# A change to a kernel

A Trainium2 kernel in Tile. Each change is traced through the code before it is run; then its result is given, and at the end why.

## The inputs

From the reference program:

~~~python
D_MODEL = 1024
BATCH = 1
SEQ = 512
DEPTH = 2
EPS_RMS = 1e-6
EPS_LN = 1e-5
W_CONV = D_MODEL
CONV_K = 31
W_POOL = D_MODEL
POOL_WINDOWS = (2, 4, 8, 16)
POOL_GROUPS = len(POOL_WINDOWS)
POOL_GW = W_POOL // POOL_GROUPS
W_EVEN_IN = 3 * W_CONV + 2 * W_POOL
W_EVEN_MIX = W_CONV + W_POOL
LRU_HEADS = 12
LRU_HD = 128
W_LRU = LRU_HEADS * LRU_HD
LRU_CONV_K = 4
LRU_C = 8.0
N_EVEN = (DEPTH + 1) // 2
N_ODD = DEPTH // 2
N_A_LAYERS = DEPTH // 2
N_B_LAYERS = DEPTH - N_A_LAYERS
SSM_GROUP = 16
SSM_GROUPS = D_MODEL // SSM_GROUP
SSM_STATE = 64
SSM_CHUNK = 128
DT_MIN = 1e-3
DT_MAX = 1e-1
HEAD_DIM = 64
N_HEADS = D_MODEL // HEAD_DIM
N_KV_HEADS = N_HEADS // 4
GQA_GROUP = N_HEADS // N_KV_HEADS
WINDOW = 128
ATTN_BLOCK = 128
ROPE_THETA = 500000.0
ROT_DIM = HEAD_DIM // 4
D_FF = 4 * D_MODEL
PLE_DIM = 256
RMS_EPS = 1e-6
NEG_INF = -1e30
_drawn_inputs = setup_inputs
def setup_inputs(seed=0):
    out = dict(first_inputs(seed))
    for name, value in second_inputs(seed + 1).items():
        if name != "x":
            out[name + "_2"] = value
    return out
def setup_inputs(seed=0):
    import zlib
    import numpy as np
    out = dict(_drawn_inputs(seed))
    spreads = {}
    factors = {'norm_even': 4.147,
     'conv_a_b': 8.0,
     'ln_a_g': 8.0,
     'ln_a_b': 8.0,
     'pool_b': 8.0,
     'norm_odd': 6.184,
     'b_rg': 8.0,
     'b_ig': 8.0,
     'norm_mix_2': 6.611,
     'ssm_lambda_re_2': 64.0,
     'ssm_log_dt_2': 2.714,
     'ssm_b_re_2': 3.684,
     'ssm_b_im_2': 3.704,
     'ssm_c_re_2': 3.753,
     'ssm_c_im_2': 3.718,
     'kv_norm_2': 8.0,
     'attn_sinks_2': 24.665,
     'norm_ple_2': 8.0,
     'norm_final_2': 7.99}
    for name, (base, spread) in spreads.items():
        noise = np.random.default_rng([zlib.crc32(name.encode()), seed]).standard_normal(out[name].shape)
        drawn = base * np.exp(spread * noise) if base else spread * noise
        out[name] = __import__('jax').numpy.asarray(drawn.astype(out[name].dtype))
    for name, factor in factors.items():
        out[name] = (out[name] * factor).astype(out[name].dtype)
    return out
~~~

## The kernel

This version passes the check below. Parts that the changes do not touch are left out, as marked.

~~~python
from contextlib import ExitStack, contextmanager, nullcontext
import numpy as np
import concourse.bass as bass
import concourse.tile as tile
from concourse import mybir
F32 = mybir.dt.float32
F32R = mybir.dt.float32r
I32 = mybir.dt.int32
BF16 = mybir.dt.bfloat16
AF = mybir.ActivationFunctionType
ALU = mybir.AluOpType
PSUM = bass.MemoryType.PSUM
T = 512
D = 1024
KC = 31
def pack_w(w):
    k, n = w.shape
    return np.ascontiguousarray(w.reshape(k // 128, 128, n // 128, 128).transpose(2, 1, 0, 3)).reshape(n // 128, 128, k)
def group_w(w):
    n, p, k = w.shape
    c = 1024 // k
    return np.ascontiguousarray(w.reshape(n // c, c, p, k).transpose(0, 2, 1, 3)).reshape(n // c, p, 1024)
def cols(v):
    return np.ascontiguousarray(v.reshape(-1, 128).T)
class Vecs:
    def __init__(self):
        self.parts, self.at, self.n = [], {}, 0
    def add(self, name, a):
        self.at[name] = (self.n, a.shape[1])
        self.parts.append(a)
        self.n += a.shape[1]
    def array(self):
        return np.ascontiguousarray(np.concatenate(self.parts, axis=1))
PF = np.arange(1024).reshape(8, 8, 16).transpose(0, 2, 1).reshape(-1)
PT = np.arange(512).reshape(64, 8).T.reshape(-1)
QH = np.array([[(2 * kp) * 4 + i, (2 * kp + 1) * 4 + i] for kp in range(2) for i in range(4)]).reshape(-1)
QP = (QH[:, None] * 64 + np.arange(64)[None]).reshape(-1)
def gcols(v):
    return cols(v[PF])
def pair_n(a):
    r = a.reshape((32, 2, 64) + a.shape[2:])
    r = np.moveaxis(r, 0, 2)
    return np.ascontiguousarray(r).reshape((128, 32) + a.shape[2:])
def host_layout(i):
    f = {}
    f["xT"] = np.ascontiguousarray(i["x"][0].T[PF]).reshape(8, 128, T)
    f["w_in_even"] = pack_w(i["w_in_even"][0][PF])
    f["pool_w"] = group_w(np.stack([pack_w(i["pool_w"][0, g]) for g in range(4)]).reshape(8, 128, 256))
    f["w_out_even"] = pack_w(i["w_out_even"][0][:, PF])
    f["w_in_odd"] = pack_w(i["w_in_odd"][0][PF])
    f["w_rig"] = np.stack([i["w_rg"][0], i["w_ig"][0]], axis=2).reshape(12, 128, 256)
    f["w_out_odd"] = pack_w(i["w_out_odd"][0][:, PF])
    f["pT"] = np.stack([i["p_2"][0, 0][PT].T.reshape(2, 128, T), i["p_2"][1, 0].T.reshape(2, 128, T)])
    f["w_proj"] = np.stack([group_w(pack_w(i["w_ple_proj_2"][l][:, PF])) for l in range(2)])
    f["w_gate"] = np.stack([pack_w(i["w_ple_gate_2"][l][PF][:, PF]) for l in range(2)])
    f["w_up"] = np.stack([pack_w(i["w_up_2"][l][PF]) for l in range(2)])
    f["w_down"] = np.stack([pack_w(i["w_down_2"][l][:, PF]) for l in range(2)])
    g = i["ssm_w_glu_2"][0][PF]
    f["w_glu"] = pack_w(np.concatenate([g[:, :1024][:, PF], g[:, 1024:][:, PF]], axis=1))
    f["w_k"] = pack_w(i["w_k_2"][PF])
    f["w_v"] = np.ascontiguousarray(i["w_v_2"][PF].reshape(2, 4, 128, 256).transpose(0, 2, 1, 3)).reshape(2, 128, 1024)
    f["w_q"] = pack_w(i["w_q_2"][0][PF][:, QP])
    f["w_o"] = np.stack([group_w(pack_w(i["w_o_2"][0][QP[:512]][:, PF])), group_w(pack_w(i["w_o_2"][0][QP[512:]][:, PF]))])
    b = lambda n: pair_n(i[n][0]).reshape(128, 8, 64).transpose(1, 0, 2)
    c = lambda n: pair_n(i[n][0].transpose(0, 2, 1)).reshape(128, 8, 64).transpose(1, 0, 2)
    g = lambda a: np.repeat(a.reshape(32, 2, 1, 16), 64, axis=2).reshape(8, 4, 128, 16).transpose(0, 2, 1, 3).reshape(8, 128, 64)
    f["bc"] = np.ascontiguousarray(np.concatenate([b("ssm_b_re_2"), b("ssm_b_im_2"), c("ssm_c_re_2"), c("ssm_c_im_2"),
                                                   g(i["final_norm"]), g(i["norm_mix_2"][0])], axis=2))
    v = Vecs()
    v.add("g_even", gcols(i["norm_even"][0]))
    v.add("conv_a_w", np.ascontiguousarray(i["conv_a_w"][0].reshape(KC, 8, 128).transpose(2, 1, 0)).reshape(128, 8 * KC))
    v.add("conv_a_b", cols(i["conv_a_b"][0]))
    v.add("ln_g", cols(i["ln_a_g"][0]))
    v.add("ln_b", cols(i["ln_a_b"][0]))
    v.add("pool_b", cols(i["pool_b"][0]))
    v.add("pool_scale", cols(i["pool_scale"][0]))
    v.add("g_odd", gcols(i["norm_odd"][0]))
    v.add("conv_c_w", np.ascontiguousarray(i["conv_c_w"][0].reshape(4, 12, 128).transpose(2, 1, 0)).reshape(128, 48))
    v.add("conv_c_b", cols(i["conv_c_b"][0]))
    v.add("b_rg", cols(i["b_rg"][0]))
    v.add("b_ig", cols(i["b_ig"][0]))
    v.add("lam", cols(i["lru_lambda"][0]))
    v.add("log_dt", np.repeat(i["ssm_log_dt_2"][0].reshape(32, 2).T, 64, axis=0))
    v.add("lam_re", pair_n(i["ssm_lambda_re_2"][0]))
    v.add("lam_im", pair_n(i["ssm_lambda_im_2"][0]))
    v.add("d", cols(i["ssm_d_2"][0]))
    v.add("g_fin1", gcols(i["final_norm"]))
    v.add("g_fin1_d", cols(i["final_norm"]))
    v.add("g_mix0_d", cols(i["norm_mix_2"][0]))
    for l in range(2):
        v.add(f"g_mix{l}", gcols(i["norm_mix_2"][l]))
# ... lines 92 to 94 left out
    v.add("g_fin2", gcols(i["norm_final_2"]))
    v.add("sinks", np.repeat(i["attn_sinks_2"][0][QH].reshape(1, 16), 128, axis=0))
    f["vecs"] = v.array()
    c = Vecs()
    c.add("ident", np.eye(128, dtype=np.float32))
    fix = np.zeros((128, 30), np.float32)
    o = 0
    for w in (2, 4, 8, 16):
        fix[:, o:o + w] = w / np.minimum(np.arange(1, w + 1), w).astype(np.float32)
        o += w
    c.add("fix", fix)
    c.add("eye16", np.tile(np.eye(16, dtype=np.float32), (8, 1)))
    c.add("chunk", np.repeat(np.arange(64, dtype=np.float32)[None], 128, axis=0))
    c.add("half", np.repeat(np.repeat(np.eye(2, dtype=np.float32)[::-1], 64, axis=0), 16, axis=1))
    c.add("not0", np.repeat((np.arange(64) > 0).astype(np.float32)[None], 128, axis=0))
    f["consts"] = c.array()
    inv = np.float32(500000.0) ** (-np.arange(0, 16, 2, dtype=np.float32) / np.float32(16))
    ang = np.arange(T, dtype=np.float32)[None, :] * inv[:, None].astype(np.float32)
    cs, sn = np.cos(ang, dtype=np.float32), np.sin(ang, dtype=np.float32)
    ct, st = np.ones((2, 64, T), np.float32), np.zeros((2, 64, T), np.float32)
    ct[:, 0:8], ct[:, 8:16], st[:, 0:8], st[:, 8:16] = cs, cs, -sn, sn
    f["rope"] = np.stack([ct.reshape(128, T), st.reshape(128, T)])
    qi = np.arange(128)[:, None] + 128
    kj = np.arange(256)[None, :]
    band = (kj <= qi) & (qi - kj < 128)
    mask = np.where(band, 0.0, -1e30).astype(np.float32)
    first = np.where(kj <= qi - 128, 0.0, -1e30).astype(np.float32)
    f["mask"] = np.concatenate([mask, first], axis=1)
    return f, v.at, c.at
class Kern:
    LOOK = 3
    X0, X1, WARM, EARLY, EAGER = 0, (0, 1), 24, 0, 2
    SMALLP, BN = 3000, 0
    NACT, CACT = range(8), range(0, 8, 2)
    LNC, LNS = (6, 3), (7, 2)
    YA, LNP, SQB, TS = 3, 2, 3, (8, 0, 0)
    SQX, EPOS = (0, 2, 5), (0, 4)
    BOOST = 400
    on_pool = frozenset(range(107))
    def __init__(self, ctx, tc, I, O, vat, cat):
        self.tc, self.nc, self.I, self.O = tc, tc.nc, I, O
        self.vat, self.cat = vat, cat
        P = lambda name, bufs, **k: ctx.enter_context(tc.tile_pool(name=name, bufs=bufs, **k))
        self.p_const = P("const", 1)
        self.p_raw = P("raw", 2)
        self.p_hi = P("whi", 3)
        self.p_lo = P("wlo", 3)
        self.p_h = P("h", 10)
        self.p_xg = P("xg", 16)
        self.p_s = P("small", 4)
        self.ps_st = P("stats", 1, space=PSUM)
        self.dram = P("dram", 1, space=bass.MemoryType.DRAM)
        self.chunks, self.prepped, self.next_prep, self.next_get = [], {}, 0, 0
    _uid = 0
    def uid(self):
        Kern._uid += 1
        return Kern._uid
    @contextmanager
    def phase(self, sq=("sq", 2), accs=1, **banks):
        u = self.uid()
        with self.tc.tile_pool(name=f"ps{u}", bufs=1, space=PSUM, reuse_waits="tile") as self.ps:
            with self.tc.tile_pool(name=f"l{u}", bufs=1, reuse_waits="tile") as self.p_l:
                self.banks, self.sq, self.accs = banks, sq, accs
                yield
    def H(self, name="h"):
        return self.p_h.tile([128, T], F32, tag="h", name=name)
    p_m = None
    def L(self, tag, bufs=1, dt=F32, shape=(128, T)):
        p = self.p_m if self.p_m and tag in ("acc", "sq", "rs") else self.p_l
        return p.tile(list(shape), dt, tag=tag, name=tag, bufs=bufs)
    def X(self):
        return [self.p_xg.tile([128, T], F32R, tag="xg", name="xg") for _ in range(2)]
    def LR(self, tag, bufs):
        return [self.L(tag, bufs, F32R) for _ in range(2)]
    def bank(self, tag="mm"):
        if tag == "st":
            return self.ps_st.tile([128, T], F32, tag="st", name="st")
        return self.ps.tile([128, T], F32, tag=tag, name=tag, bufs=self.banks[tag])
    def V(self, name, j=0, n=1):
        o, w = self.vat[name]
        return self.vecs[:, o + j:o + j + n]
    def act(self, out, in_, func, scale=1.0, bias=0.0):
        self.nc.scalar.activation(out=out, in_=in_, func=func, scale=scale, bias=bias)
    def tt(self, out, a, b, op, eng=None):
        (eng or self.nc.vector).tensor_tensor(out=out, in0=a, in1=b, op=op)
    def mul(self, out, a, b, eng=None):
        self.tt(out, a, b, ALU.mult, eng)
    def add(self, out, a, b, eng=None):
        self.tt(out, a, b, ALU.add, eng)
    def sub(self, out, a, b, eng=None):
        self.tt(out, a, b, ALU.subtract, eng)
    def stt(self, out, a, s, b, op0, op1):
        self.nc.vector.scalar_tensor_tensor(out=out, in0=a, scalar=s, in1=b, op0=op0, op1=op1)
    def ts(self, out, a, s1, op0, s2=None, op1=None, eng=None):
        (eng or self.nc.vector).tensor_scalar(out=out, in0=a, scalar1=s1, scalar2=s2, op0=op0, **({} if op1 is None else {"op1": op1}))
    def after(self, engine=mybir.EngineType.PE):
        return self.tc.issue_after([i for i in self.nc.cur_bb.bb.instructions if i.engine == engine][-1])
    def later(self, n):
        return self.tc.high_priority(offset=-n)
    def queue_w(self, ap, kt, tag=None):
        self.chunks.append((ap, kt, tag))
    def prep(self, n, tags=None):
# ... lines 197 to 201 left out
        with self.tc.high_priority(offset=self.BOOST if n > 3 else 0):
            raw = self.p_raw.tile([128, 1024], F32, tag="raw", name="raw")
            nc.sync.dma_start(out=raw[:, :w], in_=ap)
            hi = self.L(*tags[0], F32R, (128, m)) if tags else self.p_hi.tile([128, 1024], F32R, tag="hi", name="hi")
            self.act(hi[:, :w], raw[:, :w], AF.Copy)
            lo = self.L(*tags[1], F32R, (128, m)) if tags else self.p_lo.tile([128, 1024], F32R, tag="lo", name="lo")
            self.sub(lo[:, :w], raw[:, :w], hi.bitcast(F32)[:, :w], nc.gpsimd if n in self.on_pool else None)
        self.prepped[n] = (hi, lo)
    def get_w(self):
        n = self.next_get
        self.next_get += 1
        while self.next_prep <= min(n + self.LOOK, len(self.chunks) - 1, self.hold - 1):
            self.prep(self.next_prep)
            self.next_prep += 1
        return self.prepped.pop(n)
    def mm3(self, out, w, wk, x, start, stop):
        hi, lo = w
        xh, xl = x
        sl = slice(wk * 128, wk * 128 + 128)
        mm = self.nc.tensor.matmul
        mm(out, hi[:, sl], xh, start=start, stop=False)
        mm(out, hi[:, sl], xl, start=False, stop=False)
        mm(out, lo[:, sl], xh, start=False, stop=stop)
    def split(self, x, tiles, g=None):
        hi, lo = tiles
        if g is None:
            self.act(hi, x, AF.Copy)
            self.sub(lo, x, hi.bitcast(F32))
        else:
            self.act(hi, x, AF.Copy, scale=g)
            self.stt(lo, x, g, hi.bitcast(F32), ALU.mult, ALU.subtract)
        return hi, lo
    def mtile(self, xs, tag="mm", o=None):
        o = self.bank(tag) if o is None else o
        w = self.get_w()
        for k, x in enumerate(xs):
            self.mm3(o, w, k, x, k == 0, k == len(xs) - 1)
        return o
    def square_sum(self, hs, g=None, eng=None):
        acc = self.L("acc", self.accs)
        first = None
        for k, h in enumerate(hs):
            q = self.L(*self.sq)
            if eng:
                self.mul(q, h, h, eng)
            else:
                self.act(q, h, AF.Square, scale=1.0 if g is None else self.V(g, k))
            if k == 0:
                first = q
# ... lines 251 to 253 left out
    def sums(self, hs, w):
        n = w.shape[-1]
        st = self.bank("st")
        for k, h in enumerate(hs):
            q = self.p_xg.tile([128, T], F32, tag="xg", name="sq")
            self.act(q, h, AF.Square)
            for b in range(4):
                self.nc.tensor.matmul(st[:, b * n:b * n + n], q[:, b * 128:b * 128 + 128], w[:, k], start=k + b == 0, stop=k == 7 and b == 3)
        return st[:, 0:4 * n]
    def columns(self, acc, st, o):
        with self.tc.high_priority(offset=1500):
            for b in range(4):
                self.nc.tensor.matmul(st[:, o + b:o + b + 1], acc[:, b * 128:b * 128 + 128], self.ones[:, 0:1], start=True, stop=True)
    def rsqrt_col(self, v):
        w = v.shape[-1]
        s = self.p_s.tile([128, 16], F32, tag="rs", name="rs_s")
        y, e = s[:, 0:w], s[:, w:2 * w]
        with self.tc.high_priority(offset=1500):
            self.ts(y.bitcast(I32), v.bitcast(I32), -0.5, ALU.mult, float(0x5F3759DF), ALU.add)
            for _ in range(3):
                self.stt(e, y, -0.5, y, ALU.mult, ALU.mult)
                self.mul(e, e, v)
                self.stt(y, e, 1.5, y, ALU.add, ALU.mult)
        return y
    def rms_col(self, acc, eps=1e-6, tag="st"):
        st = self.bank(tag)
        self.columns(acc, st, 0)
        v = self.p_s.tile([128, 4], F32, tag="v", name="v_s")
        with self.tc.high_priority(offset=1500):
            self.ts(v, st[:, 0:4], 1.0 / D, ALU.mult, eps, ALU.add)
        return self.rsqrt_col(v)
    def spread_bank(self, d, tag="st"):
        with self.tc.high_priority(offset=1500):
            bc = self.bank(tag)
            for b in range(4):
                self.nc.tensor.matmul(bc[:, 128 * b:128 * b + 128], d[:, b:b + 1].to_broadcast([128, 128]), self.ident, start=True, stop=True)
        return bc
    def spread(self, d, bufs=1, tag="st"):
        out = self.L("rs", bufs)
        self.act(out, self.spread_bank(d, tag), AF.Copy)
        return out
    def rstd(self, hs, tag="st"):
        return self.spread(self.rms_col(self.square_sum(hs), tag=tag), tag=tag)
    def consts(self):
        nc = self.nc
        self.vecs = self.p_const.tile([128, self.I["vecs"].shape[1]], F32, name="vecs")
        nc.sync.dma_start(out=self.vecs, in_=self.I["vecs"])
        ct = self.p_const.tile([128, self.I["consts"].shape[1]], F32, name="ctile")
        nc.scalar.dma_start(out=ct, in_=self.I["consts"])
        C = lambda n: ct[:, self.cat[n][0]:self.cat[n][0] + self.cat[n][1]]
        self.ident, self.fix, self.eye16, self.chunk, self.not0 = (C(n) for n in ("ident", "fix", "eye16", "chunk", "not0"))
        self.half = C("half")
        self.halfpi = self.p_const.tile([128, 1], F32, name="halfpi")
        nc.gpsimd.memset(self.halfpi, 1.5707963267948966)
        self.ones = self.p_const.tile([128, 128], F32, name="ones")
        nc.vector.memset(self.ones, 1.0)
        o = self.bank("st")
        for _ in range(self.WARM):
            nc.tensor.matmul(o[:, 0:128], self.ones, self.ones, start=True, stop=True)
        warm = self.p_const.tile([128, 1], F32, name="warm")
        self.act(warm, self.halfpi, AF.Silu)
        self.tab, self.U, self.acc12 = [], [], []
    def load_x(self, ps=None):
        h = []
        for k in range(8):
            if ps is not None and k == self.X0:
                ps += self.proj_in(1, "big", 16)
            t = self.H("h")
            self.nc.sync.dma_start(out=t, in_=self.I["xT"][k])
            h.append(t)
            for _ in range(self.X1.count(k)):
                self.prep(self.next_prep)
                self.next_prep += 1
        return h
    def even(self, h, behind_norm, extra, tables):
        nc = self.nc
        hw = self.L("hw", 1, F32, (128, 8 * KC))
        self.ts(hw, self.V("conv_a_w", 0, 8 * KC), 0.5, ALU.mult)
        xu, acc = [], None
        for k in range(8):
            q = self.L("b", 9)
            if k in self.SQX:
                self.mul(q, h[k], h[k], nc.gpsimd)
            else:
                self.act(q, h[k], AF.Square)
            xu.append(self.split(h[k], self.LR("big", 16), self.V("g_even", k)))
            if k == 0:
                acc = q
# ... lines 342 to 344 left out
        first = [self.bank() for _ in range(4)]
        ws = [self.get_w() for _ in range(2)]
        for k in range(8):
            for o, w in zip(first, ws):
                self.mm3(o, w, k, xu[k], k == 0, k == 7)
        def more(i, ks):
            for k in ks:
                with self.after():
                    self.mm3(first[i], ws[i], k, xu[k], k == 0, k == 7)
        ws += [self.get_w() for _ in range(2)]
        more(2, range(self.EPOS[0]))
        st = self.bank("st")
        with self.after():
            self.columns(acc, st, 0)
        v = self.p_s.tile([128, 4], F32, tag="v", name="v_s")
        with self.tc.high_priority(offset=1500):
            self.ts(v, st[:, 0:4], 1.0 / D, ALU.mult, 1e-6, ALU.add)
        if self.BN == 0:
            behind_norm()
# ... lines 364 to 366 left out
        more(2, range(self.EPOS[0], self.EPOS[1]))
        with self.after():
            rb = self.spread_bank(rc)
        rs = self.L("rs")
        with self.tc.high_priority(offset=1500):
            self.act(rs, rb, AF.Copy)
        more(2, range(self.EPOS[1], 8))
        more(3, range(8))
        xg = []
        for k in range(8):
            n = self.L("pl", 3)
            self.stt(n, h[k], self.V("g_even", k), rs, ALU.mult, ALU.mult)
            xg.append(self.split(n, self.X()))
        us = []
        for c in range(8):
            th = self.L("th", 2)
            u = self.L("b", 9)
            if c < self.EAGER:
                pv, pg = first[2 * c:2 * c + 2]
                self.mul(th, pg, rs)
                pg = th
                self.mul(u, pv, rs)
                pv = u
            else:
                pv = self.mtile(xg)
                pg = self.mtile(xg)
            self.act(th, pg, AF.Tanh, scale=0.5)
            self.stt(u, th, 1.0, pv, ALU.add, ALU.mult)
            us.append(u)
            if c == self.EAGER - 1:
                if self.BN == 2:
                    behind_norm()
                extra()
        csum = None
        with self.later(4000):
            for c in range(0, 8, 2):
                cs = (c, c + 1)
                ps = [self.bank("cv") for _ in cs]
                for j in range(KC - 2, -1, -1):
                    s = KC - 1 - j
                    for q, y in zip(cs, ps):
                        w = hw[:, q * KC + j:q * KC + j + 1]
                        if s == 1:
                            self.act(y[:, 1:], us[q][:, :T - 1], AF.Identity, scale=w, bias=self.V("conv_a_b", q))
                            self.act(y[:, 0:1], self.ones[:, 0:1], AF.Copy, scale=self.V("conv_a_b", q))
                        else:
                            self.stt(y[:, s:], us[q][:, :T - s], w, y[:, s:], ALU.mult, ALU.add)
                for q, y in zip(cs, ps):
                    self.stt(us[q], us[q], hw[:, q * KC + KC - 1:q * KC + KC], y, ALU.mult, ALU.add)
                    if q == 1:
                        csum = self.L("b", 9)
                        self.add(csum, us[0], us[1])
                    elif q > 1:
                        self.add(csum, csum, us[q])
        conv = us
        yb, ds = [], {}
        def pooled(g):
            w = 2 << g
            ds[g] = []
            for c in range(2):
                pb = self.mtile(xg)
                v = self.L("v", 2)
                self.act(v, pb, AF.Copy)
                cur, sh = v, 1
                while sh < w:
                    n = self.L("pl", 3)
                    nc.scalar.copy(out=n[:, :sh], in_=cur[:, :sh])
                    self.add(n[:, sh:], cur[:, sh:], cur[:, :T - sh])
                    cur, sh = n, sh * 2
                o = w - 2
                self.mul(cur[:, :w], cur[:, :w], self.fix[:, o:o + w])
                self.stt(v, cur, 1.0 / w, v, ALU.mult, ALU.subtract)
                ds[g].append(self.split(v, self.LR("d", 6)))
        pooled(0)
        for g in range(4):
# ... lines 442 to 444 left out
            for c in range(2):
                pg = self.mtile(xg)
                sg = self.L("gt", 3)
                self.act(sg, pg, AF.Silu)
                gates.append(sg)
            if g % 2 == 0:
                pw = self.get_w()
            for c in range(2):
                op = self.bank()
                for k in range(2):
                    self.mm3(op, pw, (g % 2) * 4 + c * 2 + k, ds[g][k], k == 0, k == 1)
                t = gates[c]
                self.stt(t, op, self.V("pool_b", 2 * g + c), t, ALU.add, ALU.mult)
                yb.append(self.split(t, self.LR("big", 16), self.V("pool_scale", 2 * g + c)))
        mu = self.bank("st")
        nc.tensor.matmul(mu, self.ones, csum, start=True, stop=True)
        qs = []
        for c in range(9):
            if c < 8:
                with self.after(mybir.EngineType.DVE) if c else nullcontext():
                    self.stt(conv[c], mu, -1.0 / D, conv[c], ALU.mult, ALU.add)
                q = self.L("sq", self.SQB)
                self.act(q, conv[c], AF.Square)
                qs.append(q)
            if c == 2:
                acc = self.L("acc")
            if c > 1:
                with self.after(mybir.EngineType.DVE):
                    self.add(acc, acc if c > 2 else qs[0], qs[c - 1])
        for m in range(8):
            o = self.mtile(yb)
            self.add(h[m], o, h[m])
        ga, ya = [], []
        for c in range(8):
            pg, w = self.bank(), self.get_w()
            for k in range(8):
                if (c, k) == self.LNC:
                    with self.after():
                        rc = self.rms_col(acc, 1e-5)
                    tables(1)
                if (c, k) == self.LNS:
                    with self.after():
                        lrs = self.spread(rc)
                with self.after() if self.LNC <= (c, k) <= self.LNS else nullcontext():
                    self.mm3(pg, w, k, xg[k], k == 0, k == 7)
            g = self.L("big", 16)
            self.act(g, pg, AF.Silu)
            ga.append(g)
        def normed(c):
            self.mul(conv[c], conv[c], lrs)
            self.act(conv[c], conv[c], AF.Silu, scale=self.V("ln_g", c), bias=self.V("ln_b", c))
        def gated(c):
            self.mul(conv[c], conv[c], ga[c])
        def halved(c):
            ya.append(self.split(conv[c], self.LR("big", 16)))
        for c in range(10 + self.LNP):
            for f, k in ((normed, c), (gated, c - self.LNP), (halved, c - self.LNP - 1)):
                if 0 <= k < 8:
                    with self.after(mybir.EngineType.DVE) if c else nullcontext():
                        f(k)
        tables(2)
        n = self.YA
        ws, os = [self.get_w() for _ in range(n)], [self.bank() for _ in range(n)]
        for k in range(8):
            for o, w in zip(os, ws):
                self.mm3(o, w, k, ya[k], k == 0, k == 7)
        for m in range(8):
            o = os[m] if m < n else self.mtile(ya)
            self.add(h[m], o, h[m])
        return h
    def queue_even(self):
        I = self.I
# ... lines 517 to 531 left out
    G, LAG, XR = 2, 3, 2
    ODD_MS = (range(0, 7), range(7, 8))
    LRU = 300
    def queue_odd(self):
        I = self.I
        for n in range(-self.LAG, 12):
            if n + self.LAG < 12:
                self.queue_w(I["w_in_odd"][n + self.LAG], 8)
            if n >= 0:
                self.queue_w(I["w_rig"][n], 2, "wr")
                self.queue_w(I["w_in_odd"][12 + n], 8)
        for ms in self.ODD_MS:
            for q in range(2):
                for m in ms:
                    self.queue_w(I["w_out_odd"][m][:, 768 * q:768 * q + 768], 6)
    def odd(self, h):
        nc = self.nc
        xg = [self.split(h[k], self.X(), self.V("g_odd", k)) for k in range(8)]
        acc = self.square_sum(h)
        rs = None
        ysp = []
        heads = {}
        G = self.G
        for n in range(-self.LAG, 12):
            if n + self.LAG < 12:
                n += self.LAG
                px = self.mtile(xg)
                if rs is None:
                    rs = self.spread(self.rms_col(acc))
                xr = self.L("xr", self.XR)
                self.mul(xr, px, rs)
                xc = self.L("xc", 2 + self.LAG)
                self.act(xc, xr, AF.Identity, scale=self.V("conv_c_w", 4 * n + 3), bias=self.V("conv_c_b", n))
                for j in range(3):
                    s = 3 - j
                    self.stt(xc[:, s:], xr[:, :T - s], self.V("conv_c_w", 4 * n + j), xc[:, s:], ALU.mult, ALU.add)
                heads[n] = xc, self.split(xc, self.LR("xs", 2 + 2 * self.LAG))
                n -= self.LAG
            if n < 0:
# ... lines 571 to 576 left out
            if n % G == 0:
                grp = [self.L(t, 2, F32, (128, G, T)) for t in ("x", "i", "gt")]
            x, i, gt = (t[:, n % G] for t in grp)
            self.act(x, pr, AF.Sigmoid, bias=self.V("b_rg", n))
            self.act(i, pi, AF.Sigmoid, bias=self.V("b_ig", n))
            self.ts(x, x, self.sp4[:, n:n + 1], ALU.mult, 0.0, ALU.add, eng=nc.gpsimd)
            self.mul(i, i, xc, nc.gpsimd)
            pg = self.mtile(xg, "yp")
            self.mul(gt, pg, rs)
            if n % G == G - 1:
                with self.later(self.LRU):
                    ysp += self.lru(*grp)
        out = [None] * 8
# ... lines 590 to 598 left out
        return out
    def lru(self, x, i, gt):
        nc = self.nc
        e, u = (self.L(t, 1, F32, (128, self.G, T)) for t in "eu")
        self.act(u, gt, AF.Tanh, scale=0.5)
        self.stt(gt, u, 1.0, gt, ALU.add, ALU.mult)
        self.act(u, x, AF.Tanh)
        self.act(e, x, AF.Exp, scale=-2.0)
        self.act(x, u, AF.Sqrt)
        self.ts(e, e, 0.5, ALU.mult, 0.5, ALU.add, eng=nc.gpsimd)
        self.stt(u, u, 1.0, e, ALU.add, ALU.mult)
        self.stt(u, u, 2.0, e, ALU.subtract, ALU.mult)
        self.stt(x, u, -2.0, x, ALU.mult, ALU.mult)
        self.mul(x, x, i)
        self.ts(u, u, -2.0, ALU.mult, -1.0, ALU.add, eng=nc.gpsimd)
        ys = []
        for k in range(self.G):
            y = e[:, k]
            nc.vector.tensor_tensor_scan(out=y, data0=u[:, k], data1=x[:, k], initial=0.0, op0=ALU.mult, op1=ALU.add)
            self.stt(y, y, 0.5, gt[:, k], ALU.mult, ALU.mult)
            ys.append(self.split(y, self.LR("y", 24)))
        return ys
    def odd_out(self, m, o, h):
        n = self.H("h3")
        v = lambda a: a.rearrange("p (c s) -> p s c", s=8)
        self.add(n.rearrange("p (s c) -> p s c", s=8), v(o), v(h))
        if len(self.tab):
            r = self.L("xc", 2 + self.LAG)
            self.act(r.rearrange("p (s c) -> p s c", s=8), n.rearrange("p (s c) -> p s c", s=8)[:, ::-1], AF.Copy)
            du = self.dram.tile([128, T], F32, name=f"du{m}")
            self.nc.gpsimd.dma_start(out=du.rearrange("(s h) (g c) -> h g s c", s=8, g=8).rearrange("h g s c -> (h g) s c"),
                                     in_=r.rearrange("p (s c) -> p s c", s=8))
            U = self.p_xg.tile([128, 8, 64], F32, tag="xg", name="U")
            self.nc.gpsimd.dma_start(out=U.rearrange("p g c -> p (g c)"), in_=du)
            self.U.append(U)
            for k, g in enumerate((1.0, self.V("g_fin1", m))):
                q = self.L(*(self.sq if m else ("acc", 2)))
                self.act(q, n, AF.Square, scale=g)
                if m == 0:
                    self.acc12.append(q)
# ... lines 639 to 641 left out
    def exp_small(self, x, w, P, out=None):
        nc = self.nc
        k, r, p = P("xs_k"), P("xs_r"), P("xs_p")
        self.ts(k, x, 1.4426950408889634, ALU.mult, 126.0, ALU.min)
        self.ts(k, k, -126.0, ALU.max, 12582912.0, ALU.add)
        self.ts(k, k, -12582912.0, ALU.add)
        self.stt(r, k, -0.693359375, x, ALU.mult, ALU.add)
        self.stt(r, k, 2.12194440054690583e-4, r, ALU.mult, ALU.add)
        self.ts(p, r, 1.0 / 5040, ALU.mult)
        for c in (1 / 720, 1 / 120, 1 / 24, 1 / 6, 0.5, 1.0):
            self.stt(p, p, c, r, ALU.add, ALU.mult)
        self.ts(k, k, 127.0, ALU.add, 8388608.0, ALU.mult)
        ki = P("xs_i", I32)
        nc.vector.tensor_copy(out=ki, in_=k)
# ... lines 656 to 658 left out
    def odd_vectors(self):
        P = lambda nm, dt=F32: self.L("sv_" + nm, 1, dt, (128, 12))
        lam = self.V("lam", 0, 12)
        na, u, s, z, p, q = P("na"), P("su"), P("ss"), P("sz"), P("sp"), P("sq")
        self.act(na, lam, AF.Abs)
        self.ts(na, na, -1.0, ALU.mult)
# ... lines 665 to 675 left out
        C = lambda nm, w: self.p_const.tile([128, w], F32, name=nm)
# ... lines 677 to 688 left out
        src = x
# ... lines 690 to 695 left out
    def table_small(self):
        nc = self.nc
        P = lambda n, dt=F32: self.L("ts_" + n, 1, dt, (128, 32))
# ... lines 699 to 704 left out
        th = P("th")
        self.mul(th, lim, dt)
        r = self.reduce_angle(th, 32, None, "sa")
        sn, cs, sh, ab = P("sn"), P("cs"), P("sh"), P("ab")
        with self.tc.high_priority(offset=1500):
# ... lines 710 to 747 left out
        m8, th8 = self.p_const.tile([128, 32], F32, name="m8"), P("th8")
# ... lines 749 to 755 left out
    SHARED, OWN, HOT, TLATE = 4, 8, 9000, 8000
    def tables(self, small):
        nc = self.nc
        Q = lambda n, w, bufs=1: self.L("tq_" + n, bufs, F32, (128, w))
# ... lines 760 to 769 left out
        for ft in range(8):
            eng = nc.gpsimd if ft < self.OWN else nc.vector
            eng2 = nc.gpsimd if ft < self.SHARED else nc.vector
            tS, tO, tM, tR = (self.dram.tile([p, w], F32, name=f"{n}{ft}")
# ... lines 774 to 785 left out
            for q in range(2):
# ... lines 787 to 813 left out
                F = lambda n, b=1: Q(n, 256, b).rearrange("p (a j h) -> p a j h", a=2, j=8)
                def cmul(out, a, b, c, d, op, eng):
                    u = F("u" if eng is nc.gpsimd else "u2")
                    self.tt(out, a, b, ALU.mult, eng)
                    self.tt(u, c, d, ALU.mult, eng)
                    self.tt(out, out, u, op, eng)
# ... lines 820 to 872 left out
    def proj_in(self, l, tag, bufs):
        ps = []
        for k in range(2):
            t = self.L(tag, bufs)
            self.nc.sync.dma_start(out=t, in_=self.I["pT"][l, k])
            ps.append(t)
        return ps
    def proj(self, l, ps, tag, bufs, out_tag, out_bufs):
        xs = [self.split(t, self.LR(tag, bufs)) for t in ps]
        out = self.dram.tile([8, 128, T], F32, name=f"proj{l}")
        w = []
        def block(m):
            if m % 4 == 0:
                w.append(self.get_w())
            o = self.bank()
            for k in range(2):
                self.mm3(o, w[-1], (m % 4) * 2 + k, xs[k], k == 0, k == 1)
            t = self.L(out_tag, out_bufs)
            self.act(t, o, AF.Copy)
            self.nc.scalar.dma_start(out=out[m], in_=t)
        return out, block
    def queue_proj(self, l):
        for c in range(2):
            self.queue_w(self.I["w_proj"][l, c], 8)
    hold = 10000
    def queue_glu(self):
        self.hold = len(self.chunks) + 2
        for m in range(8):
            self.queue_w(self.I["w_glu"][m], 8)
            self.queue_w(self.I["w_glu"][8 + m], 8)
    GLAG, FILL, AHEAD = 5, (4, 2, 1, 3, 1, 1, 1, 1, 1, 1), 1
    B0P = B1P = ()
    SEQ = 1
    def s5(self, h, fill, glu):
        nc = self.nc
        U = self.U
        ys = []
        live = {}
        Rs = []
        def enter(ft):
            tS, tO, tM, tR = self.tab[ft]
            S = self.L("x", 2, F32, (128, 2, 512))
            if ft % 2:
                O = [self.p_xg.tile([128, 4, 128], F32, tag="xg", name="O") for _ in range(2)]
            else:
                o = self.L("i", 2, F32, (128, 8, 128))
                O = o[:, 0:4], o[:, 4:8]
# ... lines 920 to 930 left out
        def rotations(*fts):
            for ft in fts:
                R = self.L("y", 24, F32, (128, 2, 256))
                nc.sync.dma_start(out=R.rearrange("p r n -> p (r n)"), in_=self.tab[ft][3])
                Rs.append(R)
# ... lines 936 to 940 left out
        def behind(f, *a, **k):
            with self.after():
                f(*a, **k)
        def fillers(n):
            for _ in range(n):
                behind(*next(blocks))
# ... lines 947 to 951 left out
        s = self.p_s.tile([128, 24], F32, tag="st", name="st_s")
        v, t = s[:, 0:8], s[:, 8:12]
        with self.tc.high_priority(offset=1500):
# ... lines 955 to 960 left out
        with self.tc.high_priority(offset=1500):
# ... lines 962 to 981 left out
        def states(ft):
            S, O, M = live[ft]
# ... lines 984 to 991 left out
            C, N = (R[:, k].rearrange("p (a c) -> p a c", a=4) for k in range(2))
# ... lines 993 to 1016 left out
        def leave(ft):
# ... lines 1018 to 1030 left out
            dy = self.dram.tile([128, T], F32, name=f"dy{ft}")
# ... lines 1032 to 1045 left out
        def part(i, k):
            self.mm3(gb[i], gw[i], k, ys[k], k == 0, k == 7)
        enter(2)
        def advance(ft):
            states(ft)
            live["dve"] = [i for i in nc.cur_bb.bb.instructions if i.engine == mybir.EngineType.DVE][-1]
# ... lines 1052 to 1084 left out
    def glu(self, h, ys, gb):
        for m in range(8):
            pa, pb = (gb[2 * m + k] if m < 2 else self.mtile(ys) for k in range(2))
            s = self.L("xs", 2 + 2 * self.LAG)
            self.act(s, pb, AF.Tanh, scale=0.5)
            self.stt(s, s, 1.0, pa, ALU.add, ALU.mult)
            self.stt(h[m], s, 0.5, h[m], ALU.mult, ALU.add)
        return h
    def queue_mlp(self, l):
        I = self.I
        for half in range(2):
            for m in range(16):
                self.queue_w(I["w_up"][l, 16 * half + m], 8)
            for m in range(8):
                for q in range(2):
                    k = 2048 * half + 1024 * q
                    self.queue_w(I["w_down"][l, m][:, k:k + 1024], 8)
# ... lines 1102 to 1105 left out
        for half in range(2):
# ... lines 1107 to 1134 left out
    def rstd_of(self, acc):
        return self.spread(self.rms_col(acc))
    def queue_gate(self, l):
        for m in range(8):
            self.queue_w(self.I["w_gate"][l, m], 8)
# ... lines 1140 to 1165 left out
    def queue_attn(self):
        I = self.I
        for m in range(2):
            self.queue_w(I["w_k"][m], 8)
        for n, c in (("v", (0, 1)), ("q", (0, 1))) if self.VF else (("q", (0, 1)), ("v", (0, 1))):
            for m in c:
                self.queue_w(I["w_" + n][m], 8)
        for m in range(2, 8):
            self.queue_w(I["w_q"][m], 8)
        for kp in range(2):
            for m in range(4):
                self.queue_w(I["w_o"][kp, m], 8)
    def roped(self, o, n, tiles, scale):
        nc = self.nc
        q = self.L("rq", self.RQ)
# ... lines 1181 to 1189 left out
        hi, lo = tiles
        self.act(hi, q, AF.Copy, scale=scale)
        self.stt(lo, q, scale, hi.bitcast(F32), ALU.mult, ALU.subtract)
        return hi, lo
    def attention(self, h):
        nc = self.nc
        mm = nc.tensor.matmul
        big = lambda: self.L("o", 4, F32R, (128, 4, T))
# ... lines 1198 to 1215 left out
        rs = self.spread(rc)
# ... lines 1217 to 1221 left out
        qs, live, outs = {}, {}, {}
        def query(n, part, tag="mm"):
            if part == 0:
                live["q"] = self.bank(tag), self.get_w()
            o, w = live["q"]
            for k in range(4 * part, 4 * part + 4):
                self.mm3(o, w, k, xq[k], k == 0, k == 7)
            if part:
                qs[n] = self.roped(o, n, self.LR("q", 8), 0.125)
# ... lines 1231 to 1249 left out
        def scores(u):
# ... lines 1251 to 1254 left out
            P = self.L("P", 2, F32, (128, 2, 2, 256))
            sm = self.p_s.tile([128, 24], F32, tag="sm", name="sm")
# ... lines 1257 to 1287 left out
        def turned(u):
            s, b = divmod(u, 4)
            P = live[u]
# ... lines 1291 to 1332 left out
        def output(kp, m, tag):
            if m % 2 == 0:
                live["w"] = self.get_w()
            o = self.bank(tag)
            for k in range(4):
                self.mm3(o, live["w"], (m % 2) * 4 + k, [x[:, k] for x in outs[kp]] if kp else outs[kp][k], k == 0, k == 3)
            self.add(h[m], o, h[m])
        def behind(f, *a):
            if self.FORCE:
                with self.after():
                    f(*a)
            else:
                f(*a)
# ... lines 1346 to 1353 left out
        for _ in range(self.APRE[0]):
# ... lines 1355 to 1374 left out
    SQP, RQ, VF, ROPEQ = 1, 2, 0, 1
    APRE = 2, 0
    AFILL = 2, 1, 1, 1, 1, 1, 1, 1, 1, 1, 1, 1, 1, 1, 1, 1
    ORDER = "sfvft"
    ORDER0 = "fsft"
    FORCE = True
    HALVES = slice(0, 256), slice(256, 512)
    def final(self, h):
# ... lines 1383 to 1395 left out
        with self.after(mybir.EngineType.DVE):
            for c in self.HALVES:
                bs = range(c.start // 128, c.stop // 128)
                st, bc = self.bank("st"), self.bank()
                v = self.p_s.tile([128, 4], F32, tag="v", name="v_s")
# ... lines 1401 to 1416 left out
    FPOOL = 0, 4
    def store(self, h):
        q = self.nc.sync, self.nc.scalar, self.nc.gpsimd
        for k in range(8):
            q[k % 2].dma_start(out=self.O["yT"][k], in_=h[k])
    def run(self, upto="final"):
        stages = ["even", "odd", "s5", "glu", "mlp0", "ple0", "attn", "mlp1", "ple1", "final"]
        last = stages.index(upto)
        on = lambda n: stages.index(n) <= last
# ... lines 1426 to 1460 left out
            def extra():
                if on("odd"):
                    with self.after(mybir.EngineType.DVE), self.later(3000):
                        self.odd_vectors()
                if on("s5"):
                    self.ft = self.tables(self.small)
                    tables(0)
            def behind_norm():
                if on("s5"):
                    if self.BN:
                        with self.after(mybir.EngineType.DVE):
                            self.small = next(small)
                    else:
                        self.small = next(small)
            def tables(i):
                if on("s5"):
                    with self.later(self.TLATE if i == 0 else 0), self.after(mybir.EngineType.DVE) if i else nullcontext():
                        for _ in range(self.TS[i]):
                            next(self.ft)
# ... lines 1480 to 1484 left out
                    def fill():
                        blocks = []
                        for l in range(1 if early else 2):
                            pj[l], block = self.proj(l, self.proj_in(l, "xs", 2 + 2 * self.LAG), "y", 24, "y", 24)
                            blocks += [(block, m) for m in range(8)]
                        return blocks
# ... lines 1491 to 1496 left out
        with self.tc.tile_pool(name="m", bufs=1, reuse_waits="tile") as self.p_m:
# ... lines 1498 to 1514 left out
def kernel(**inputs):
# ... lines 1516 to 1519 left out
    ins = {k: nc.dram_tensor(f"in_{k}", a.shape, mybir.dt.from_np(a.dtype), kind="ExternalInput").ap() for k, a in feeds.items()}
    outs = {"yT": nc.dram_tensor("out_yT", (8, 128, T), F32, kind="ExternalOutput").ap()}
# ... lines 1522 to 1530 left out
~~~

## The check

Each version is built for the chip and then run in the instruction-level simulator with its race detector on. The run must end, and the outputs must be finite and agree with the reference within bounds. A version can fail by a data race, a semaphore race, a deadlock, NaN or inf, wrong values, a read of memory that it has not written, or a refusal by the build. The simulator fills memory that was never written with NaN and refuses most reads of bytes that still belong to an earlier tile. Tile gives a tile its slot at its first write; tiles of one tag take their slots in the order in which the code first writes them, while other ready work may be reordered; a deadlock over slots is found when the kernel is built. The race detector takes semaphore waits and drains, with what follows from them, as order. Queue order serves between TensorE's matmuls and transposes, except in the row-tile case below; on another engine it does not order a compute instruction's write after an earlier compute instruction's read, whatever the distance. It also counts as data races, when nothing orders them, two engines on one PSUM bank and 32-partition quadrant, reads included; two matmuls from different row tiles of one tiling mode into one bank and quadrant; and two Pool instructions in which different Q7 cores both read or both write the same 16 partitions, the cores being counted from each operand's start partition. A wait on an engine's compute instruction covers its earlier compute instructions. Most reads of SBUF or PSUM bytes last written under another tensor's name are refused, padding included.

## Change 1, to the kernel above

~~~diff
--- before.py
+++ after.py
@@ -41,6 +41,12 @@
     r = a.reshape((32, 2, 64) + a.shape[2:])
     r = np.moveaxis(r, 0, 2)
     return np.ascontiguousarray(r).reshape((128, 32) + a.shape[2:])
+def conv_rows(w):
+    k, a, o, p = np.arange(3)[:, None, None, None], np.arange(4)[:, None, None], np.arange(4)[:, None], np.arange(4)
+    j = KC - 1 - (4 * (4 * k - a + 3) + p - o)
+    taps = np.where(((j >= 0) & (j < KC))[..., None], w[np.clip(j, 0, KC - 1)], np.float32(0))
+    r = taps.reshape(3, 4, 4, 4, 8, 16, 8).transpose(4, 1, 6, 2, 0, 5, 3)
+    return np.ascontiguousarray(r).reshape(8, 128, 192)
 def host_layout(i):
     f = {}
     f["xT"] = np.ascontiguousarray(i["x"][0].T[PF]).reshape(8, 128, T)
@@ -68,8 +74,8 @@
                                                    g(i["final_norm"]), g(i["norm_mix_2"][0])], axis=2))
     v = Vecs()
     v.add("g_even", gcols(i["norm_even"][0]))
-    v.add("conv_a_w", np.ascontiguousarray(i["conv_a_w"][0].reshape(KC, 8, 128).transpose(2, 1, 0)).reshape(128, 8 * KC))
-    v.add("conv_a_b", cols(i["conv_a_b"][0]))
+    f["conv_a_w"] = conv_rows(i["conv_a_w"][0])
+    v.add("conv_a_b", np.repeat(i["conv_a_b"][0].reshape(32, 32).T, 4, axis=0))
     v.add("ln_g", cols(i["ln_a_g"][0]))
     v.add("ln_b", cols(i["ln_a_b"][0]))
     v.add("pool_b", cols(i["pool_b"][0]))
@@ -106,6 +112,7 @@
     c.add("eye16", np.tile(np.eye(16, dtype=np.float32), (8, 1)))
     c.add("chunk", np.repeat(np.arange(64, dtype=np.float32)[None], 128, axis=0))
     c.add("half", np.repeat(np.repeat(np.eye(2, dtype=np.float32)[::-1], 64, axis=0), 16, axis=1))
+    c.add("own", np.tile(np.repeat(np.eye(8, dtype=np.float32), 4, axis=0), (4, 1)))
     c.add("not0", np.repeat((np.arange(64) > 0).astype(np.float32)[None], 128, axis=0))
     f["consts"] = c.array()
     inv = np.float32(500000.0) ** (-np.arange(0, 16, 2, dtype=np.float32) / np.float32(16))
@@ -129,6 +136,7 @@
     LNC, LNS = (6, 3), (7, 2)
     YA, LNP, SQB, TS = 3, 2, 3, (8, 0, 0)
     SQX, EPOS = (0, 2, 5), (0, 4)
+    TAPP = ()
     BOOST = 400
     on_pool = frozenset(range(107))
     def __init__(self, ctx, tc, I, O, vat, cat):
@@ -302,7 +310,7 @@
         nc.scalar.dma_start(out=ct, in_=self.I["consts"])
         C = lambda n: ct[:, self.cat[n][0]:self.cat[n][0] + self.cat[n][1]]
         self.ident, self.fix, self.eye16, self.chunk, self.not0 = (C(n) for n in ("ident", "fix", "eye16", "chunk", "not0"))
-        self.half = C("half")
+        self.half, self.own = C("half"), C("own")
         self.halfpi = self.p_const.tile([128, 1], F32, name="halfpi")
         nc.gpsimd.memset(self.halfpi, 1.5707963267948966)
         self.ones = self.p_const.tile([128, 128], F32, name="ones")
@@ -327,8 +335,6 @@
         return h
     def even(self, h, behind_norm, extra, tables):
         nc = self.nc
-        hw = self.L("hw", 1, F32, (128, 8 * KC))
-        self.ts(hw, self.V("conv_a_w", 0, 8 * KC), 0.5, ALU.mult)
         xu, acc = [], None
         for k in range(8):
             q = self.L("b", 9)
@@ -377,54 +383,83 @@
             n = self.L("pl", 3)
             self.stt(n, h[k], self.V("g_even", k), rs, ALU.mult, ALU.mult)
             xg.append(self.split(n, self.X()))
-        us = []
+        conv, csum, ready = [None] * 8, None, {}
+        def phases(c, u):
+            cu = self.dram.tile([128, T], F32, name=f"cu{c}")
+            nc.sync.dma_start(out=cu, in_=u)
+            zs = []
+            for q in range(4):
+                z = self.L("big", 16).rearrange("p (g t) -> p g t", g=4)
+                nc.gpsimd.memset(z[0:96, :, 0:3], 0.0)
+                for a in range(4):
+                    src = bass.AP(cu.tensor, cu.offset + 16384 * q, [[128, 32], [4096, 4], [1, 125 + a]])
+                    nc.sync.dma_start(out=z[32 * a:32 * a + 32, :, 3 - a:128], in_=src)
+                zs.append(z)
+            ready[c] = zs
+        def taps(c):
+            wd = self.L("wd", 2, F32, (128, 192))
+            nc.sync.dma_start(out=wd, in_=self.I["conv_a_w"][c])
+            self.act(wd, wd, AF.Copy, scale=0.5)
+            ws = []
+            for k in range(3):
+                w = self.L(*(("sq", self.SQB), ("gt", 3))[c % 2])
+                self.tt(w.rearrange("p (g d o) -> p g d o", g=16, d=8),
+                        wd[:, 64 * k:64 * k + 64].rearrange("p (g o) -> p g o", g=16).unsqueeze(2).to_broadcast([128, 16, 8, 4]),
+                        self.own.unsqueeze(1).unsqueeze(3).to_broadcast([128, 16, 8, 4]), ALU.mult, nc.gpsimd if c in self.TAPP else None)
+                ws.append(w)
+            ready[c] = ready[c], ws
+        def convolve(c):
+            zs, ws = ready.pop(c)
+            y = self.bank("cv")
+            for q in range(4):
+                for k in range(3):
+                    for g in range(4):
+                        w = ws[k][:, 32 * (4 * q + g):32 * (4 * q + g) + 32]
+                        with self.after():
+                            nc.tensor.matmul(y[32 * g:32 * g + 32, 128 * q + 4 * k:128 * q + 128], w, zs[q][:, g, 0:128 - 4 * k],
+                                             start=k == 0, stop=k == 2, tile_position=(0, 32 * g))
+            o = self.L("v", 2)
+            for q in range(4):
+                self.act(o[:, 128 * q:128 * q + 128], y[:, 128 * q:128 * q + 128], AF.Identity, bias=self.V("conv_a_b", 4 * c + q))
+            cy = self.dram.tile([T, 128], F32, name=f"cy{c}")
+            nc.scalar.dma_start(out=cy.rearrange("(q p) t -> p q t", p=128), in_=o.rearrange("p (q t) -> p q t", q=4))
+            conv[c] = self.L("b", 9)
+            nc.sync.dma_start(out=conv[c], in_=cy.rearrange("(h p) t -> h (p t)", p=4))
         for c in range(8):
             th = self.L("th", 2)
-            u = self.L("b", 9)
+            u = self.L("pl", 3)
             if c < self.EAGER:
                 pv, pg = first[2 * c:2 * c + 2]
                 self.mul(th, pg, rs)
                 pg = th
-                self.mul(u, pv, rs)
-                pv = u
+                m = self.L("v", 2)
+                self.mul(m, pv, rs)
+                pv = m
             else:
                 pv = self.mtile(xg)
                 pg = self.mtile(xg)
             self.act(th, pg, AF.Tanh, scale=0.5)
-            self.stt(u, th, 1.0, pv, ALU.add, ALU.mult)
-            us.append(u)
+            p4 = lambda x: x.rearrange("p (t o) -> p t o", o=4)
+            self.stt(u.rearrange("p (o t) -> p t o", o=4), p4(th), 1.0, p4(pv), ALU.add, ALU.mult)
+            phases(c, u)
             if c == self.EAGER - 1:
                 if self.BN == 2:
                     behind_norm()
                 extra()
-        csum = None
-        with self.later(4000):
-            for c in range(0, 8, 2):
-                cs = (c, c + 1)
-                ps = [self.bank("cv") for _ in cs]
-                for j in range(KC - 2, -1, -1):
-                    s = KC - 1 - j
-                    for q, y in zip(cs, ps):
-                        w = hw[:, q * KC + j:q * KC + j + 1]
-                        if s == 1:
-                            self.act(y[:, 1:], us[q][:, :T - 1], AF.Identity, scale=w, bias=self.V("conv_a_b", q))
-                            self.act(y[:, 0:1], self.ones[:, 0:1], AF.Copy, scale=self.V("conv_a_b", q))
-                        else:
-                            self.stt(y[:, s:], us[q][:, :T - s], w, y[:, s:], ALU.mult, ALU.add)
-                for q, y in zip(cs, ps):
-                    self.stt(us[q], us[q], hw[:, q * KC + KC - 1:q * KC + KC], y, ALU.mult, ALU.add)
-                    if q == 1:
-                        csum = self.L("b", 9)
-                        self.add(csum, us[0], us[1])
-                    elif q > 1:
-                        self.add(csum, csum, us[q])
-        conv = us
+            if c:
+                taps(c - 1)
+            if c > 1:
+                convolve(c - 2)
         yb, ds = [], {}
         def pooled(g):
             w = 2 << g
             ds[g] = []
             for c in range(2):
                 pb = self.mtile(xg)
+                if g == 0:
+                    if c == 0:
+                        taps(7)
+                    convolve(6 + c)
                 v = self.L("v", 2)
                 self.act(v, pb, AF.Copy)
                 cur, sh = v, 1
@@ -456,6 +491,9 @@
                 t = gates[c]
                 self.stt(t, op, self.V("pool_b", 2 * g + c), t, ALU.add, ALU.mult)
                 yb.append(self.split(t, self.LR("big", 16), self.V("pool_scale", 2 * g + c)))
+        csum = self.L("b", 9)
+        for c in range(1, 8):
+            self.add(csum, csum if c > 1 else conv[0], conv[c])
         mu = self.bank("st")
         nc.tensor.matmul(mu, self.ones, csum, start=True, stop=True)
         qs = []
@@ -494,9 +532,11 @@
             self.mul(conv[c], conv[c], lrs)
             self.act(conv[c], conv[c], AF.Silu, scale=self.V("ln_g", c), bias=self.V("ln_b", c))
         def gated(c):
-            self.mul(conv[c], conv[c], ga[c])
+            v, ga[c] = ga[c], self.L("d", 6)
+            p4 = lambda x: x.rearrange("p (t o) -> p t o", o=4)
+            self.mul(p4(ga[c]), conv[c].rearrange("p (o t) -> p t o", o=4), p4(v))
         def halved(c):
-            ya.append(self.split(conv[c], self.LR("big", 16)))
+            ya.append(self.split(ga[c], self.LR("big", 16)))
         for c in range(10 + self.LNP):
             for f, k in ((normed, c), (gated, c - self.LNP), (halved, c - self.LNP - 1)):
                 if 0 <= k < 8:
~~~

### Trace

1. The diff, hunk by hunk.
- `conv_rows`: new host array, [8, 128, 192].
- `host_layout`: `conv_a_w` leaves `vecs` and becomes its own feed; `conv_a_b` becomes [128, 32].
- `consts`: adds `own`, 8 columns. `TAPP = ()`. `self.own` is bound.
- `even`: `hw` is removed; `us` and the VectorE convolution go. New are `phases` (DRAM `cu{c}`, 4 tiles of "big"), `taps` ("wd", 2 slots; "sq"/"gt", 3 each), and `convolve` (PSUM "cv", "v", DRAM `cy{c}`, "b").
- `u` moves from "b" to "pl"; eager `pv` goes to "v".
- `pooled(0)` carries taps 7 and convolutions 6 and 7.
- `csum` is summed after the gate loop.
- `gated` writes a "d" tile; `halved` splits it.

2. Host weights. `j = KC - 1 - (4 * (4 * k - a + 3) + p - o)` has shape (3,4,4,4). The transpose (4,1,6,2,0,5,3) gives c, a, d, o, k, g, p: row 32a+4d+o, column 64k+4g+p. Lag is 4(4k+3-a)+p-o. The largest useful lag, 30, occurs at coarse lag 8 (k=2, a=3) or less; coarse lag 8 with p=1, o=3 gives 29+1=30. Coarse lag reaches 11, so all 31 taps are covered, and out-of-range ones are zero. Correction of the coarse figure: 4·2+3-a with a=3 is 8; the conclusion stands.

3. Input layout. `u.rearrange("p (o t) -> p t o", o=4)` stores time 4t+o at o·128+t. In DRAM, channel ch and phase o start at 512ch+128o. The source `[[128, 32], [4096, 4], [1, 125 + a]]` at 16384q has row 4d+o and g stepping 8 channels; q steps 32. The largest index is 49152+3968+12288+127 = 65535, the last of 128×512. In range.

4. Is `z` fully written? For a=0, memset fills 0:3 and the DMA 3:128. For a=1 the DMA starts at 2, for a=2 at 1, for a=3 at 0, where the memset of partitions 0:96 does not reach. All 128 columns have a writer, and `z[.., t']` holds u at t'-(3-a). Memset and DMAs overlap at columns 1 and 2; both name the tile and Tile orders them. The Pool memset starts at partition 0, so each core keeps its own 16.

5. Does the hand-built `bass.AP(cu.tensor, ...)` lose the dependence on the store of `u`? It keeps the tensor and offset of `cu`, and an access pattern consists of precisely tensor, offset and steps, which is what access history needs. No line shows a tile handle refusing these attributes; some uncertainty stays.

6. Masked weights. `own` row 32a+4d+o has a one in column d. The product views are [128,16,8,4] on all sides; three free dimensions, as `cmul` uses in its "p a j h" views. `w` column 32(4q+g)+4d+p belongs to channel 32q+8g+d, the channel of `z` row d at (q, g). Scale 0.5 is applied on `wd`, replacing `hw`.

7. Matmul, c=0, q=0, g=0. k=0 writes columns 0:128, k=1 4:128, k=2 8:128, from `z` 0:128, 0:124, 0:120. Output column t receives coarse time t-4k-(3-a), matching step 2. At q=3 the columns are 384:512.

8. Does `start` at q=1 spoil q=0 in the same bank and quadrant? The Trainium skill's PSUM page says `first_mm` clears written bits over bank × quadrant, not data. For a given g, q=0 has k=0,1,2 done before q=1 starts, and `self.after()` holds that order. Four g's lie in four quadrants. No group is open when another clears.

9. Tiling legality. M=32, K=128, output partitions 32g, `tile_position=(0, 32 * g)`: column tile equals output start, row tile always 0. The race rule concerns row tiles only. Both operands are F32, of one dtype; the forced full column group named for float32r does not arise.

10. PSUM readers. All 48 matmuls precede the four ScalarE reads in code, so Tile's same-bank dependency within the tensor holds the reads behind later matmuls too. Every column is written with k=0.

11. Output layout. `o` partition 32g+4d+p, column 128q+t, goes to `cy` row 128q+32g+4d+p = 4·channel+p. The load `(h p) t -> h (p t)` returns channel rows in phase-major time. Bias `repeat(b.reshape(32,32).T, 4)` has row 4(8g+d)+p and column 4c+q, as read.

12. Is phase-major time restored? Mean, squares and `lrs` work column by column, so they stay consistent. `gated` reads conv as `(o t) -> t o` against `(t o)` of `ga` and writes natural order. `halved` splits that, and `h` is added in natural order.

13. Slots, "big" (16). After `xu`'s readers, `z` takes 4 per c: c=0..3 fill 16. At c=4, z0 is needed back; `convolve(0)` was issued at c=2. At c=7 z3 is needed back, and `convolve(3)` was issued at c=5. `yb` follows convolutions 6 and 7. Late, 8 `ga` plus 16 `ya`: `ya` 0..3 fill the eight free ones, and `ya` k needs `ga` slots freed by `gated`, which runs earlier for each k. No cycle.

14. "sq" and "gt". taps(0) at c=1, taps(2) at c=3 after convolve(0) at c=2; taps(6) at c=7 after convolve(4) at c=6. taps(7) in `pooled(0)` after convolve(5) at c=7. `ready` is a list after `phases`, a pair after `taps`, popped once. Gates take "gt" only after convolve(7).

15. "b" (9): the eight squares die into `acc`, which `columns` reads early. Eight `conv` plus `csum` make nine. "v" (2): the eager `m`, freed by the `stt` that forms `u`, then `o` and `pooled`'s `v`; these two free by a DMA store or by the split. "pl" (3): `u` frees once stored. "d" (6): one new tile per c, read one step later. "wd": two slots, three users spaced by a loop trip.

16. Does `self.after()` latch onto a late table instruction? At c=2 the `mtile` calls come between `extra()` and `convolve(0)`, so the last TensorE instruction is one of the projection. `tables` is partly left out; its own order is unseen.

17. Removed waits. The VectorE chain and its `later(4000)` went whole; `csum` now waits on the eight `conv` loads through Tile. Space: per partition, `hw` -992, `vecs` -896, `wd` +1536, `own` +32, a net decrease of 320 bytes. No growth.

18. Weighing. The algebra closes for the first, middle and last trip, and slots free before reuse. The riskiest new access is the raw DRAM pattern over `cu`, closed by its tensor and offset and the bound 65535. Next is column tiling with repeated `start`, closed by step 8. No failing line is found; a pass is forecast, with doubt over builder handling of the raw pattern.

Verdict before the run: it passes the check (chance of passing: 77 in 100).

### Result

The version passed the check.

## Why change 1 passed

A near version deadlocked:

~~~text
DeadlockException: Deadlock detected!
Tile hi_4510 (needed by I-4511, InstActivation from kernel.py::185) is waiting for a slot of tag 'hi' (without tag= or offset=, a tile's tag is its name) of pool 'whi' (bufs=3); all of that tag's slots are held by hi_4331, hi_4364, hi_4415.
Tile raw_4520 (needed by I-4521, InstDMACopy from kernel.py::212) is waiting for a slot of tag 'raw' (without tag= or offset=, a tile's tag is its name) of pool 'raw' (bufs=2); all of that tag's slots are held by raw_4508, raw_4514.
[cut]
~~~

From that version to this one:

~~~diff
--- before.py
+++ after.py
@@ -419,5 +419,5 @@
                             nc.tensor.matmul(y[32 * g:32 * g + 32, 128 * q + 4 * k:128 * q + 128], w, zs[q][:, g, 0:128 - 4 * k],
                                              start=k == 0, stop=k == 2, tile_position=(0, 32 * g))
-            o = self.L("b", 9)
+            o = self.L("v", 2)
             for q in range(4):
                 self.act(o[:, 128 * q:128 * q + 128], y[:, 128 * q:128 * q + 128], AF.Identity, bias=self.V("conv_a_b", 4 * c + q))
@@ -428,10 +428,10 @@
         for c in range(8):
             th = self.L("th", 2)
-            u = self.L("b", 9)
+            u = self.L("pl", 3)
             if c < self.EAGER:
                 pv, pg = first[2 * c:2 * c + 2]
                 self.mul(th, pg, rs)
                 pg = th
-                m = self.L("pl", 3)
+                m = self.L("v", 2)
                 self.mul(m, pv, rs)
                 pv = m
@@ -533,6 +533,7 @@
             self.act(conv[c], conv[c], AF.Silu, scale=self.V("ln_g", c), bias=self.V("ln_b", c))
         def gated(c):
-            v = ga[c].rearrange("p (t o) -> p o t", o=4)
-            self.mul(v, conv[c].rearrange("p (o t) -> p o t", o=4), v)
+            v, ga[c] = ga[c], self.L("d", 6)
+            p4 = lambda x: x.rearrange("p (t o) -> p t o", o=4)
+            self.mul(p4(ga[c]), conv[c].rearrange("p (o t) -> p t o", o=4), p4(v))
         def halved(c):
             ya.append(self.split(ga[c], self.LR("big", 16)))
~~~

The tight place is tag "big" with 16 slots, late in `even`. `ga` takes 8 of them, and `ya` takes 16: eight pairs, each held until the last `self.mtile(ya)` for m = 7.

In the near version `gated` wrote back into the "big" tile. `split` reads x for both hi and lo, so `ga[k]` stayed held until its own lo was written. `halved(k)` then needs (8 - k) + 2k + 2 = 10 + k slots. That is 16 at k = 6 and 17 at k = 7. The lo of the last pair waits for the slot of `ga[7]`, which only that same lo can release. This count comes from the code.

The passing lines `v, ga[c] = ga[c], self.L("d", 6)` and `self.mul(p4(ga[c]), ...)` end the "big" tile's life at `gated`. `gated(7)` comes before `halved(7)`, so the last pair needs 14 + 2 = 16, an exact fit.

The printed part of the message names only 'hi' and 'raw'. Those are weight tiles, likely backed up behind matmuls that can never get the last `ya`; the message is cut before any "big" line.

Tag "b" likely was not the cause. The near version's `u` and `o` are transient there, and the count at `csum` is the eight `conv` and `csum`: nine of nine.

On a chip. No chip run of this version is shown, and a pass in the simulator leaves that open.

The trace in hindsight. The forecast was right. Step 13 decided it: "`ya` k needs ga slots freed by `gated`, which runs earlier". It did not recount the last pair, whose fit is exactly 16, and step 18 ranked the raw pattern over `cu` as riskier.

Step 8 is false in "No group is open when another clears": at k = 0 the matmuls for g = 0 to 3 all start before any stops, so earlier groups are open. Separate quadrants protect them.

Step 15 is false in "three users": `taps` runs eight times, so eight "wd" tiles share two slots.

The pass settles step 5's doubt about `bass.AP` for the build and simulator. Step 16 rested partly on `tables`, which is partly left out.

To carry over. When a split's source shares a tag with its hi and lo outputs, count the slots at the last split with the source still held, since it is freed only after lo is written. Writing the source into another tag removes that one slot.
